# A change to a kernel

A Trainium2 kernel in Tile. Each change is traced through the code before it is run; then its result is given, and at the end why.

## The inputs

From the reference program:

~~~python
D_MODEL = 1024
BATCH = 1
SEQ = 1024
DEPTH = 1
CHUNK = 64
Q_BLOCK = 128
SB_HEADS = 8
SB_HEAD_DIM = 64
SB_WIDTH = SB_HEADS * SB_HEAD_DIM
HG_HEADS = 4
HG_HEAD_DIM = 128
HG_WIDTH = HG_HEADS * HG_HEAD_DIM
N_BRANCH = 2
D_FF = 4 * D_MODEL
IN_COLS = 3 * SB_WIDTH + 4 * HG_WIDTH + N_BRANCH * D_MODEL
EPS = 1e-6
kernel_name = "hybrid_stickbreak_hgrn2_gated_merge"
_drawn_inputs = setup_inputs
def setup_inputs(seed: int = 0) -> dict:
    key = jax.random.key(seed)
    ks = jax.random.split(key, 14)
    f32 = jnp.float32
    def nrm(k, shape, fan_in):
        return jax.random.normal(k, shape, f32) * (fan_in ** -0.5)
    return {
        "x": jax.random.normal(ks[0], (BATCH, SEQ, D_MODEL), f32),
        "norm1_g": 1.0 + 0.05 * jax.random.normal(ks[1], (DEPTH, D_MODEL), f32),
        "w_in": nrm(ks[2], (DEPTH, D_MODEL, IN_COLS), D_MODEL),
        "b_gate": 0.05 * jax.random.normal(ks[3], (DEPTH, N_BRANCH * D_MODEL), f32),
        "lb_logits": 0.5 * jax.random.normal(ks[4], (DEPTH + 1, HG_WIDTH), f32),
        "hg_norm_g": 1.0 + 0.05 * jax.random.normal(ks[5], (DEPTH, HG_WIDTH), f32),
        "w_o_sb": nrm(ks[6], (DEPTH, SB_WIDTH, D_MODEL), SB_WIDTH),
        "w_o_hg": nrm(ks[7], (DEPTH, HG_WIDTH, D_MODEL), HG_WIDTH),
        "w_out": nrm(ks[8], (DEPTH, D_MODEL, D_MODEL), D_MODEL),
        "norm2_g": 1.0 + 0.05 * jax.random.normal(ks[9], (DEPTH, D_MODEL), f32),
        "w_ff1": nrm(ks[10], (DEPTH, D_MODEL, D_FF), D_MODEL),
        "w_ff2": nrm(ks[11], (DEPTH, D_FF, D_MODEL), D_FF),
        "final_g": 1.0 + 0.05 * jax.random.normal(ks[12], (D_MODEL,), f32),
    }
def setup_inputs(seed=0):
    import zlib
    import numpy as np
    out = dict(_drawn_inputs(seed))
    spreads = {}
    factors = {'b_gate': 6.422, 'lb_logits': 2.921, 'hg_norm_g': 3.533}
    for name, (base, spread) in spreads.items():
        noise = np.random.default_rng([zlib.crc32(name.encode()), seed]).standard_normal(out[name].shape)
        drawn = base * np.exp(spread * noise) if base else spread * noise
        out[name] = __import__('jax').numpy.asarray(drawn.astype(out[name].dtype))
    for name, factor in factors.items():
        out[name] = (out[name] * factor).astype(out[name].dtype)
    return out
~~~

## The kernel

This version passes the check below. Parts that the changes do not touch are left out, as marked.

~~~python
from collections import deque
from contextlib import ExitStack
import concourse.bass as bass
import concourse.tile as tile
from concourse import mybir
from concourse._compat import with_exitstack
from concourse.masks import make_identity
F32 = mybir.dt.float32
F32R = mybir.dt.float32r
I32 = mybir.dt.int32
U8 = mybir.dt.uint8
AF = mybir.ActivationFunctionType
# ... lines 13 to 50 left out
):
# ... lines 52 to 75 left out
    def half(name, dt=F32):
# ... lines 77 to 84 left out
    lanes = {"main": Lane(), "fill": Lane()}
    cur = ["main"]
    def after(ins, earlier):
        if earlier is not None and earlier.ins is not ins.ins:
            tc.add_manual_dep(ins.ins, earlier.ins.name, NOSYNC, reason="issue order")
        return ins
# ... lines 91 to 99 left out
    def pe(ins):
        lane = lanes[cur[0]]
        for g in lane.gates:
            after(ins, g)
# ... lines 104 to 110 left out
    def load(dst, src):
        last_load[0] = after(nc.sync.dma_start(dst, src), last_load[0])
    last_lo, attended, silu = [None], [None], [None]
    turns = {"on": False, "act": None, "dve": None}
    def in_turn(engine, ins):
        if turns["on"]:
            after(ins, turns[engine])
# ... lines 118 to 120 left out
    def hi_copy(dst, src):
        hi_last[0] = after(in_turn("act", nc.scalar.copy(dst, src)), hi_behind[0])
    def lo_sub(dst, src, hi):
        return in_turn(
            "dve",
            nc.vector.tensor_tensor(out=dst, in0=src, in1=hi.bitcast(F32), op=ALU.subtract),
        )
    def hi_lo(h, l, src):
        hi_copy(h, src)
        return lo_sub(l, src, h)
# ... lines 131 to 176 left out
    def lower_bounds():
# ... lines 178 to 180 left out
        for j in range(2):
            nc.vector.tensor_tensor(
# ... lines 183 to 185 left out
                op=ALU.subtract,
# ... lines 187 to 220 left out
    def token_rstd(src, name, scr):
        ssq = small.tile([P, 1], F32, tag="ssq1", name=f"{name}_ss", bufs=4)
        in_turn(
            "act", after(nc.scalar.activation(scr, src, AF.Square, accum_out=ssq), last_evac[0])
        )
        return inv_rms(ssq, 1, 1.0 / D, name)
    class Acts:
        def __init__(self, name):
            self.name = name
            self.t = {}
        def make(self, half, kp):
            self.t[half, kp] = (
                slot(f"{self.name}h{half}{kp}", F32R),
                slot(f"{self.name}l{half}{kp}", F32R),
            )
            return self.t[half, kp]
        def mov(self, kt, half):
            h, l = self.t[half, kt // 2]
            c = (kt % 2) * 512
            return h[:, c : c + 512], l[:, c : c + 512]
        def stat(self, kt, tb):
# ... lines 242 to 248 stand in the diff
                banks[kt] = bank(f"xnt{half}{kt}_{b0}")[:, 0 : n * P]
            open_block("main")
            transpose(
                banks[kt][:, b * P : (b + 1) * P],
                xt[4 * half + b0 + b][:, kt * P : (kt + 1) * P],
            )
        ahead = 6 if between else 0
        for kt in range(ahead):
            turn_block(kt, 0)
        if between:
            between()
        for kt in range(KT):
            hi, lo = acts.t.get((half, kt // 2)) or acts.make(half, kt // 2)
            cs = slice(kt % 2 * 512 + b0 * P, kt % 2 * 512 + (b0 + n) * P)
# ... lines 263 to 268 stand in the diff
            in_turn(
                "dve",
                nc.vector.scalar_tensor_tensor(
                    out=lo[:, cs],
                    in0=pb,
                    scalar=g,
                    in1=hi[:, cs].bitcast(F32),
                    op0=ALU.mult,
                    op1=ALU.subtract,
                ),
            )
    class Quads:
        def __init__(self):
            self.raw, self.hl, self.s1 = {}, {}, []
        @staticmethod
        def part(t, pr, n):
            return t.rearrange("p (k t) -> p k t", k=2)[:, :, pr * P : (pr + n) * P]
        def fill(self, q, b0, src, name):
            for kp in range(KT // 2):
                if b0 == 0:
                    self.raw[q, kp] = slot(f"{name}q{q}{kp}")
                pb = bank(f"{name}t{q}{b0}{kp}")
                open_block("fill")
                for j in range(2):
                    for b in range(2):
                        kt, c = 2 * kp + j, 2 * j + b
                        transpose(
                            pb[:, c * P : (c + 1) * P],
                            src[4 * q + b0 + b][:, kt * P : (kt + 1) * P],
                        )
                last_evac[0] = after(
                    nc.scalar.copy(
                        self.part(self.raw[q, kp], b0, 2), pb.rearrange("p (k t) -> p k t", k=2)
                    ),
                    last_evac[0],
                )
                if q == 0:
                    self.split(1 + kp // 2, kp % 2, self.raw[q, kp], b0, 2)
        def split(self, i, kp, src, pr=0, n=4):
            if (i, kp) not in self.hl:
                self.hl[i, kp] = tuple(slot(f"sq{n_}{i}{kp}", F32R) for n_ in "hl")
            h, l = (self.part(t, pr, n) for t in self.hl[i, kp])
            self.last_lo = hi_lo(h, l, self.part(src, pr, n))
        def sums(self, pr, n, first=True, then=True):
            r = self.raw
            def tt(out, a, b, op):
                after(
                    nc.vector.tensor_tensor(
                        out=self.part(out, pr, n),
                        in0=self.part(a, pr, n),
                        in1=self.part(b, pr, n),
                        op=op,
                    ),
                    self.last_lo,
                )
            for kp in range(2):
                if pr == 0 and first:
                    self.s1.append(slot(f"sq1{kp}"))
                if first:
                    tt(self.s1[kp], r[1, kp], r[1, kp + 2], ALU.add)
                    tt(r[1, kp], r[0, kp], r[1, kp], ALU.subtract)
                    tt(r[0, kp], self.s1[kp], r[0, kp], ALU.subtract)
            for kp in range(2):
                if then:
                    tt(r[0, kp + 2], r[0, kp + 2], r[0, kp], ALU.subtract)
        def sum_form(self, i):
# ... lines 335 to 342 left out
            for kp in range(2):
                self.split(i, kp, src[kp])
# ... lines 345 to 348 left out
    class Unit:
        late = False
        roomy = ()
# ... lines 352 to 359 left out
        def load(self, upto=None):
            self.raw = self.raw or []
            for i, dmas in list(enumerate(self.pieces))[len(self.raw) : upto]:
                if i in self.roomy:
                    r = slot(f"{self.name}r{i}")
                else:
                    r = wpool.tile([P, 1024], F32, tag="raw", name=f"{self.name}r{i}")
                for lo_c, n, src in dmas:
                    kt = src.shape[1]
                    dst = r.rearrange("p (k c) -> p k c", k=kt)
                    load(dst[:, :, lo_c : lo_c + n], src)
                self.raw.append(r)
        def split(self, upto=None):
            self.load(upto)
            self.hl = self.hl or []
            for i, r in list(enumerate(self.raw))[len(self.hl) : upto]:
                if self.wide:
                    h = slot(f"{self.name}h{i}", F32R)
                    l = slot(f"{self.name}l{i}", F32R)
                else:
                    h = wpool.tile([P, 1024], F32R, tag="whi", name=f"{self.name}h{i}")
                    l = wpool.tile([P, 1024], F32R, tag="wlo", name=f"{self.name}l{i}")
                lo = after(after(hi_lo(h, l, r), last_lo[0]), attended[0])
                if self.name == "wf1":
                    after(lo, silu[0])
                self.hl.append((h, l))
# ... lines 386 to 391 left out
    class Stream:
        def __init__(self, eager=False):
            self.eager = eager
            self.jobs = []
            self.pos = 0
            self.gen = None
        def add(self, units, body):
            self.jobs.append((units, body))
            return len(self.jobs)
        def _start(self):
            units, body = self.jobs[self.pos]
            for u in units:
                u.split()
# ... lines 405 to 407 left out
        def prefetch(self):
            nxt = []
            for us, _ in self.jobs[self.pos + 1 :]:
# ... lines 411 to 413 left out
            if nxt:
                nxt[0].split()
# ... lines 416 to 418 left out
        def step(self):
            if self.gen is None:
                if self.pos >= len(self.jobs):
                    return False
                self._start()
            open_block("fill")
# ... lines 425 to 428 left out
        def advance(self, n, upto):
            for _ in range(n):
                if self.pos >= upto or not self.step():
                    return
        def finish(self, upto):
            while self.pos < upto:
                if not self.step():
                    return
    st, front = Stream(), Stream()
# ... lines 438 to 441 left out
    def proj_half(ps, hl, mov, nk, half, wcol=lambda k: k * P, ts=slice(0, 512)):
        wh, wl = hl
        for kt in range(nk):
            c = wcol(kt)
            xh, xl = (t[:, ts] for t in mov(kt, half))
            three(ps, wh[:, c : c + P], wl[:, c : c + P], xh, xl, kt == 0, kt == nk - 1)
            if kt % 2 == 1:
                yield
    def proj_jobs(group, acts):
        def body():
            for half in range(2):
                for name, unit, ep in group:
                    ps = bank(f"{name}_{half}")
                    yield from proj_half(ps, unit.hl[0], acts.mov, KT, half)
                    ep(ps, half)
        return st.add([u for _, u, _ in group], body)
    def token_steps(name, unit, acts, tbs, epilogue, lo_last=False):
        for tb in tbs:
            ps = bank(f"{name}_{tb}")[:, 0:256]
            for lo in (False, True) if lo_last else (None,):
                for kt in range(KT):
                    sh, sl = acts.stat(kt, tb)
                    wh, wl = unit.hl[kt // 4]
                    cs = slice((kt % 4) * 256, (kt % 4 + 1) * 256)
                    if lo is None:
                        three(ps, sh, sl, wh[:, cs], wl[:, cs], kt == 0, kt == KT - 1)
                        if kt == 3:
                            yield
                    elif lo:
                        matmul(ps, sh, wl[:, cs], start=False, stop=kt == KT - 1)
                    else:
                        matmul(ps, sh, wh[:, cs], start=kt == 0, stop=False)
                        matmul(ps, sl, wh[:, cs], start=False, stop=False)
                if lo is False:
                    yield
            epilogue(ps, tb)
            yield
# ... lines 479 to 495 left out
    xn = Acts("xn")
    def first_norms(tbs):
        (l, lc), (r, rc) = halves()
        means = {}
        for tb in tbs:
# ... lines 501 to 511 left out
        for tb in tbs:
# ... lines 513 to 521 left out
        for part in range(2):
            u_qk0.split(part)
    def norm1(tbs):
        for tb in tbs:
# ... lines 526 to 547 left out
    def v_split(h):
        r = vraw.pop(h)
        nc.vector.tensor_tensor(out=r[:, 0:512], in0=r[:, 512:], in1=r[:, 0:512], op=ALU.subtract)
        vt[h] = slot(f"V{h}", F32R)
        V = vt[h].rearrange("p (t s d) -> p t s d", s=2, d=DHS)
        hi_lo(V[:, :, 0, :], V[:, :, 1, :], r[:, 0:512].rearrange("p (t d) -> p t d", d=DHS))
    def v_stat(h, tb):
        return vt[h][:, tb * P : (tb + 1) * P]
    def qk_epilogue(h):
        def ep(ps, half):
# ... lines 558 to 564 left out
            last_lo[0] = lo_sub(QL[0:64, cs], ps[0:64], QH[0:64, cs])
# ... lines 566 to 571 left out
    class FirstUnit(Unit):
        def load(self, upto=None):
            if self.raw is None:
                r = wpool.tile([P, 1024], F32, tag="raw", name=f"{self.name}r0")
                dst = r.rearrange("p (k c) -> p k c", k=KT)
                for ks in (slice(0, 4), slice(4, 8)):
                    for c, n, src in self.pieces[0]:
                        load(dst[:, ks, c : c + n], src[:, ks])
                self.raw = [r]
                self.hl = [
                    tuple(
                        wpool.tile([P, 1024], F32R, tag=n, name=f"{self.name}{n}")
                        for n in ("whi", "wlo")
                    )
                ]
        def split(self, part=None):
            if part is None:
                return
            cs = slice(part * 512, (part + 1) * 512)
            (h, l), r = self.hl[0], self.raw[0]
            hi_lo(h[:, cs], l[:, cs], r[:, cs])
    class ValuePair:
        STAT = {1: (0, 0), 2: (0, 4), 4: (1, 4)}
        def __init__(self):
            self.raw, self.hl, self.form = {}, {}, {}
            self.X, self.p4, self.u2, self.u3, self.Y = {}, {}, {}, {}, {}
        def load(self, b, kp):
            i, j = int(b[0]) - 1, int(b[1]) - 1
            c0 = (C_V, C_I)[j]
            r = slot(f"vi{b}{kp}")
            r0 = i * 512 + kp * 256
            load(
                r.rearrange("p (k c) -> p k c", k=2),
# ... lines 605 to 619 stand in the diff
                if m < 3:
                    hl = tuple(slot(f"vi{n}{m}{kp}", F32R) for n in "hl")
                else:
                    hl = tuple(
                        wpool.tile([P, 1024], F32R, tag=t, name=f"vi{t}{m}{kp}")
                        for t in ("whi", "wlo")
                    )
                hi_lo(*hl, self.raw[self.WEIGHT[m], kp])
                self.hl[m, kp] = hl
        def stat(self, m, k, tb):
            if m in self.STAT:
                half_, k0 = self.STAT[m]
                return xn.stat(k0 + k, 4 * half_ + tb)
            c = (k % 2) * 512 + tb * P
            return tuple(t[:, c : c + P] for t in self.form[m, k // 2])
        def steps(self, m, banks, start):
            for k in range(4):
                wh, wl = (t[:, (k % 2) * 512 : (k % 2 + 1) * 512] for t in self.hl[m, k // 2])
                for tb, ps in banks.items():
                    three(ps, *self.stat(m, k, tb), wh, wl, start and k == 0, k == 3, True)
                    if len(banks) > 1 and tb % 2 == 1:
                        yield
                if len(banks) == 1 and k % 2 == 1:
                    yield
        def product(self, m, banks, start):
            open_block("fill")
            for _ in self.steps(m, banks, start):
                open_block("fill")
        def p1(self, tb):
            self.X[tb] = bank(f"viX{tb}")
            yield from self.steps(1, {tb: self.X[tb]}, True)
        def p2(self, tb):
            v = half(f"v1{tb}")
            nc.scalar.copy(v, self.X[tb])
            Z = bank(f"viZ{tb}")
            yield from self.steps(2, {tb: Z}, True)
            nc.vector.tensor_tensor(out=v, in0=v, in1=Z, op=ALU.add)
            self.store(vrows, 1, 0, tb, v)
        def store(self, rows_, first, half_, tb, v):
            r0 = first + half_ * 512 + tb * P
            nc.gpsimd.dma_start(rows_[r0 : r0 + P, :], v)
        def x4(self):
            banks = {tb: bank(f"viP{tb}") for tb in range(4)}
            self.product(4, banks, True)
            for tb in range(4):
                self.p4[tb] = half(f"vp4{tb}")
                nc.scalar.copy(self.p4[tb], banks[tb])
        def x6(self):
            self.product(6, self.X, False)
            for tb in range(4):
# ... lines 670 to 672 left out
                nc.scalar.copy(self.u2[tb], self.X[tb])
        def x7(self):
            self.product(7, self.X, False)
            for tb in range(4):
                self.u3[tb] = half(f"vu3{tb}")
                nc.scalar.copy(self.u3[tb], self.X[tb])
# ... lines 679 to 683 left out
            self.product(5, self.Y, True)
            for tb in range(4):
                v = self.u3[tb]
                nc.vector.tensor_tensor(out=v, in0=v, in1=self.Y[tb], op=ALU.add)
                self.store(irows, 0, 1, tb, v)
        def y3(self):
            self.product(3, self.Y, False)
            for tb in range(4):
                v = self.u2[tb]
                nc.vector.tensor_tensor(out=v, in0=v, in1=self.Y[tb], op=ALU.add)
                self.store(irows, 0, 0, tb, v)
    irows = dram("irows", [T, HGW])
    vi = ValuePair()
    def first_job():
        name, u_qk, ep = qk_item(0)
        u_qk.__class__ = FirstUnit
        def body():
            for half_, parts in enumerate((((0, 2), (2, 2)), ((0, 4),))):
                ps = bank(f"{name}_{half_}")
                for b0, n in parts:
                    ts = slice(b0 * P, (b0 + n) * P)
                    yield from proj_half(ps[:, ts], u_qk.hl[0], xn.mov, KT, half_, ts=ts)
# ... lines 706 to 714 stand in the diff
    def qk_job(h):
        j_qk[h] = proj_jobs([qk_item(h)], xn)
    for h in range(1, 5):
        qk_job(h)
    early = {}
    formd = {(m, kp): dram(f"form{m}{kp}", [P, 2, T]) for m in (3, 5, 6, 7) for kp in range(2)}
    def early_whole(half_, j):
# ... lines 722 to 728 stand in the diff
            hi_lo(*vi.form[m, kp], r)
            for i, t in enumerate(vi.form[m, kp]):
                nc.gpsimd.dma_start(formd[m, kp][:, i, :], t.bitcast(F32))
    def early_op(out, a, b, op):
        for kp in range(2):
            nc.vector.tensor_tensor(
                out=early[out + (kp,)],
                in0=early[a + (kp,)], in1=early[b + (kp,)], op=op,
            )
    def early_at(key):
        return (early[key + (kp,)] for kp in range(2))
    QB_ORDER = (7, 0, 6, 1, 5, 2, 4, 3)
    items = [(h, qb) for h in range(NHS) for qb in QB_ORDER]
    zs, wTt, seen = {}, {}, {}
    lastsel, turn_lo = [None], [None]
    def scores(h, qb):
        open_block("main")
        nk = (qb + 1) * P
        QH, QL, KS = qk[h]
        rm = slot_n(f"rm{h}_{qb}", nk)
        step = 320 if nk == 640 else 512
        for s0 in range(0, nk, step):
# ... lines 751 to 767 left out
    nc.gpsimd.affine_select(
        out=above, in_=above, pattern=[[1, P]], compare_op=ALU.is_ge, fill=0.0, base=0,
# ... lines 770 to 774 left out
    def weights(h, qb):
# ... lines 776 to 779 left out
        for i, (a, b) in enumerate(parts):
# ... lines 781 to 789 left out
            if i == 1 or (qb == 5 and h in (2,)):
                after(sc, turn_lo[0])
    def turn(h, qb, between):
# ... lines 793 to 812 left out
        for i, (th, tl) in order[::-1] if qb == NT - 1 else order:
# ... lines 814 to 816 left out
            if qb == NT - 1 and i == 0:
                between()
# ... lines 819 to 824 left out
            hi_last[0] = after(
# ... lines 826 to 831 left out
            turn_lo[0] = in_turn(
                "dve",
                nc.vector.scalar_tensor_tensor(
                    out=tl[:, 0:n, qs], in0=src, scalar=-1.0,
                    in1=th[:, 0:n, qs].bitcast(F32), op0=ALU.add, op1=ALU.subtract,
# ... lines 837 to 841 left out
    def values(h, qc):
# ... lines 843 to 860 left out
        nc.scalar.copy(tmp[r : r + DHS, :], po[other : other + DHS, :])
# ... lines 862 to 903 left out
    def hg_job(h, key):
# ... lines 905 to 909 left out
        j_hg[h] = proj_jobs([(f"pj{key}{h}", u, ep(h))], xn)
# ... lines 911 to 916 left out
    def make_masks():
# ... lines 918 to 937 left out
        nc.vector.tensor_tensor(out=m_odd, in0=m_gt, in1=m_odd, op=ALU.subtract)
# ... lines 939 to 943 left out
    def hg_levels(h):
# ... lines 945 to 956 left out
        def pairs_of(name, n, *products):
# ... lines 958 to 960 left out
            after(hi_lo(h_, l_, t), turn_lo[0] if "sd0" in name else None)
# ... lines 962 to 983 left out
        yield
        for l in range(7):
# ... lines 986 to 988 left out
            if l <= 2:
                sums = sums_of(pairs)
# ... lines 991 to 1014 left out
            for half_, cs in halves():
# ... lines 1016 to 1020 left out
            if l == 0:
                for i, cs in halves():
                    mul(chunks(sc[:, cs]), chunks(sums[i]), over_chunks(ident))
            elif l == 1:
                lay(masks[0], sums[0], 1)
            elif l == 2:
                for m, S in zip(masks[-2:], sums):
# ... lines 1028 to 1030 left out
            elif l < 5:
                for half_, cs in halves():
                    nc.vector.copy_predicated(
                        chunks(sc[:, cs]), over_chunks(masks[l - 1]), chunks(banks[half_])
                    )
            else:
                for i, b in enumerate(blocks):
                    src = S[0:H].rearrange("p (c b t) -> p c b t", c=NT, t=H)[:, :, i, :]
                    nc.scalar.copy(chunks(sc)[b : b + H, :, b + H : b + 2 * H], src)
            yield
    def hg_tail(h):
# ... lines 1042 to 1046 left out
        for half in range(2):
# ... lines 1048 to 1052 left out
            nc.scalar.copy(ktk[:, half * 512 : half * 512 + n * P], pk[:, : n * P])
        yield
        open_block("main")
        for half in range(2):
# ... lines 1057 to 1076 left out
        yield
        ons = []
        for half in range(2):
# ... lines 1080 to 1095 left out
            yield
        for half, cs in halves():
# ... lines 1098 to 1110 left out
            yield
        ohg[h] = g
    class Split:
# ... lines 1114 to 1116 left out
        def put(self, i, src, behind=None):
            h, l = slot(f"{self.name}h{i}", F32R), slot(f"{self.name}l{i}", F32R)
            after(hi_lo(h, l, src), behind)
            self.t[i] = (h, l)
        def mov(self, kt, half):
            h, l = self.t[kt]
# ... lines 1123 to 1128 left out
    def sub(out, a, b):
        return nc.vector.tensor_tensor(out=out, in0=a, in1=b, op=ALU.subtract)
# ... lines 1131 to 1138 left out
    def out_weight_sums():
        b11, b12, b21, b22 = (out_block(i, j) for i in range(2) for j in range(2))
        plain = ((1, b11), (3, b12), (2, b22), (4, b21))
        summed = ((1, b12), (3, b22), (2, tw[1]), (4, tw[2]))
        for op, ways in ((ALU.bypass, plain), (ALU.add, summed)):
            for i, src in ways:
                for r in range(4):
                    rs = slice(r * P, (r + 1) * P)
                    after(nc.gpsimd.dma_start(tw[i][rs], src[rs], accum_op=op), lastsel[0])
                    yield
    def gate_bias(which, cb):
        return prm[:, BG + which * KT + cb : BG + which * KT + cb + 1]
    def gate_cols(which, cb):
        c0 = (C_GA, C_GB)[which] + cb * P
        return slice(c0, c0 + P)
    class RawUnit(Unit):
        late = True
        def __init__(self, cb):
            dmas = [
                [(0, P, W_IN[:, gate_cols(w, cb)].rearrange("(k p) c -> p k c", p=P))]
                for w in range(2)
            ]
            super().__init__(f"wga{cb}", dmas)
        def split(self):
            if self.hl is not None:
                return
            self.load()
            ra, rb = self.raw
# ... lines 1167 to 1174 stand in the diff
            if len(self.hl) == 1:
                t = slot(f"{self.name}t", F32R)
# ... lines 1177 to 1182 stand in the diff
            wh, wl = u.hl[wt]
            for k in range(4):
                c = (w0 + k) * P
                xh, xl = xn.mov(k0 + k, half_)
                three(
                    ps, wh[:, c : c + P], wl[:, c : c + P], xh, xl, start and k == 0, k == 3, True
                )
                if k % 2 == 1:
                    yield
        def body():
            p1, p14, g1 = (half(f"{n}_{cb}") for n in ("p1", "p14", "g1"))
            ps, p4 = bank(f"pga{cb}"), bank(f"pgq{cb}")
            if cb >= 6:
                load_g1(cb - 6)
            yield from steps_of(ps, 0, 0, 0, 0, True)
            hi_behind[0] = nc.scalar.copy(p1, ps)
            nc.scalar.dma_start(pd[cb][:, 0, :], p1)
            if cb == 0:
                u.split_t()
            st.prefetch()
            hi_behind[0] = None
            yield from steps_of(p4, 1, 0, 1, 4, True)
            add(p14, p1, p4)
            nc.gpsimd.dma_start(pd[cb][:, 1, :], p14)
            yield from steps_of(ps, 0, 4, 0, 4, False)
# ... lines 1208 to 1211 left out
        return st.add([u], body)
# ... lines 1213 to 1217 left out
    def sum_forms():
        yield from range(7)
        for i, m in enumerate((6, 5, 7, 3)):
            for kp in range(2):
# ... lines 1222 to 1224 left out
                yield
# ... lines 1226 to 1228 left out
        yield from range(8)
        gp[0].split()
    def sb_job(cp):
        src = W_OSB[:, cp * 256 : (cp + 1) * 256].rearrange("(k p) c -> p k c", p=P)
        unit = Unit(f"wo0{cp}", [[(0, 256, src)]])
        def body():
            if cp == 0:
                side.append(sum_forms())
            for j in range(2):
# ... lines 1238 to 1241 left out
                for i, cs in halves():
# ... lines 1243 to 1245 left out
                    ):
                        next(side[0], None)
                        yield
# ... lines 1249 to 1251 left out
                    else:
                        y = half(f"ys{cb}")
                        nc.scalar.copy(y, ps)
                        nc.scalar.dma_start(yd[cb][:, i, :], y)
        return st.add([unit], body)
# ... lines 1257 to 1271 left out
    class GatePair:
        def __init__(self, cb):
            self.cb = cb
        def load(self):
            cb = self.cb
            self.raw = [
                wpool.tile([P, 1024], F32, tag="raw", name=f"wg{cb}r{i}") for i in range(2)
            ]
            for i, s_, which in ((0, 0, 0), (0, 1, 1), (1, 1, 1)):
                load(
                    self.raw[i][:, s_ * 512 : (s_ + 1) * 512].rearrange("p (k c) -> p k c", k=4),
                    W_IN[i * 512 : (i + 1) * 512, gate_cols(which, cb)].rearrange(
                        "(k p) c -> p k c", p=P
                    ),
                )
            self.wo = half(f"wor{cb}")
            load(
                self.wo.rearrange("p (k c) -> p k c", k=4),
                W_OHG[:, cb * P : (cb + 1) * P].rearrange("(k p) c -> p k c", p=P),
            )
# ... lines 1292 to 1296 left out
        def split(self, behind=None):
            cb = self.cb
            r0, r1 = self.raw
            s0, s1 = slice(0, 512), slice(512, 1024)
            sub(r0[:, s0], r0[:, s1], r0[:, s0])
            sub(r1[:, s0], r1[:, s1], r0[:, s0])
            h, l = (
                wpool.tile([P, 1024], F32R, tag=t, name=f"{t}g{cb}") for t in ("whi", "wlo")
            )
            after(hi_lo(h, l, r1), behind)
            self.w = {6: (h[:, s0], l[:, s0]), 3: (h[:, s1], l[:, s1])}
            sub(r0[:, s1], r1[:, s1], r0[:, s1])
            h, l = (slot(f"tg{n}{cb}", F32R) for n in "hl")
            after(hi_lo(h, l, r0), behind)
            self.w.update({5: (h[:, s0], l[:, s0]), 7: (h[:, s1], l[:, s1])})
            h, l = (half(f"wo{n}{cb}", F32R) for n in "hl")
            hi_lo(h, l, self.wo)
            self.hg = h, l
        def product(self, i, ps, start):
            open_block("fill")
# ... lines 1317 to 1322 left out
        def hg_product(self, i):
            open_block("fill")
# ... lines 1325 to 1338 left out
        def x7(self):
            self.product(7, self.X, False)
            p1, p14 = self.p[:, 0:512], self.p[:, 512:1024]
            add(p1, p1, self.Y)
            add(p1, p1, self.X)
            add(p14, p14, self.X)
            self.gate(p1, 1)
            self.gate(p14, 0)
        def late_half(self):
            ps = self.hg_product(1)
            p1, p14, y = self.p[:, 0:512], self.p[:, 512:1024], self.y[:, 512:1024]
            mul(y, y, p14)
            mul(p1, p1, ps)
            add(y, y, p1)
# ... lines 1353 to 1363 left out
        def out(self, i, y):
            kp, j = self.cb // 2, self.cb % 2
            if i == 0:
                if (0, kp) not in mgs.t:
                    mgs.make(0, kp)
                hi_lo(*(t[:, j * 512 : (j + 1) * 512] for t in mgs.t[0, kp]), y)
# ... lines 1370 to 1375 left out
            if i == 1:
                s1 = half(f"fs1{self.cb}")
                sub(s1, a21, a22)
                put("a", a22)
                sub(a21, a11, a21)
                put("3", a21)
                sub(a11, s1, a11)
# ... lines 1383 to 1389 left out
    def gates():
        for v, n, m in zip(gates_in, gates_in[1:] + [None], gates_in[2:] + [None] * 2):
# ... lines 1392 to 1394 left out
            if n:
                n.split(v.u2_sum)
# ... lines 1397 to 1399 left out
            else:
                out_form["11"].split(1)
                last_lo[0] = v.u2_sum
                out_form["11"].split()
# ... lines 1404 to 1411 left out
    def norm2_token(tb):
# ... lines 1413 to 1415 left out
        sums = []
        for i, cs in enumerate(cuts):
            ssq = small.tile([P, 1], F32, tag="ssq1", name=f"n2_{tb}_ss{i}", bufs=4)
            after(
# ... lines 1420 to 1424 left out
            sums.append(ssq)
        r = inv_rms(sums, 1, 1.0 / D, f"n2_{tb}")
        yield
# ... lines 1428 to 1435 left out
        after(nc.gpsimd.dma_start(hd[tb], hres[tb]), last_power[0])
# ... lines 1437 to 1441 left out
    def out_ask(n, roomy=()):
        if n not in out_form:
            src = tw[int(n)] if len(n) == 1 else out_block(int(n[0]) - 1, int(n[1]) - 1)
            out_form[n] = out_unit(n, src)
            out_form[n].roomy = roomy
            out_form[n].load()
    def out_operands(w=(), m=(), behind=False):
        for n in w:
            out_ask(n)
            out_form[n].split()
        for n in m:
# ... lines 1453 to 1460 left out
            def split(n=n, raw=raw):
                for (h, l), r in zip(merged[n], raw):
                    hi_lo(h, l, r)
            if behind:
                return split
            split()
    def out_product(ps, a, w, tb, start):
        open_block("fill")
# ... lines 1469 to 1479 left out
    def out_start():
        merged["11"] = [mgs.t[0, kp] for kp in range(2)]
        merged["12"] = [mgs.t[0, kp] for kp in range(2, 4)]
        for tb in range(NT):
            hres.append(slot(f"h{tb}"))
        for tb in range(4):
# ... lines 1486 to 1489 left out
            for ins in (
                nc.scalar.activation(hres[tb][:, right], oW[tb], AF.Identity, scale=-1.0),
                nc.scalar.copy(hres[tb][:, left], oW[tb]),
# ... lines 1493 to 1506 left out
        for tb in range(4):
# ... lines 1508 to 1515 left out
        for tb in range(4):
# ... lines 1517 to 1519 left out
            turn_dve(sub(h, h, oX[tb]))
            nc.gpsimd.dma_start(hres[tb], X[rows(tb), :], accum_op=ALU.add)
# ... lines 1522 to 1526 left out
        for tb in range(4):
            out_product(oX[tb], "3", "3", tb, False)
            h = hres[tb][:, right]
            turn_dve(sub(h, h, oX[tb]))
# ... lines 1531 to 1536 left out
        for tb in range(4):
            u = pairs[tb % 2]
            (u.split if tb < 2 else u.sums)()
# ... lines 1540 to 1542 left out
            nc.gpsimd.dma_start(hres[4 + tb], X[rows(4 + tb), :], accum_op=ALU.add)
# ... lines 1544 to 1560 left out
    class UpPair:
        def __init__(self, j):
            self.j = j
        def load(self):
            self.raw = []
            for i in range(2):
                if self.j < 3:
                    r = slot(f"w1_{self.j}r{i}")
                else:
                    r = wpool.tile([P, 1024], F32, tag="raw", name=f"w1_{self.j}r{i}")
                r = r.rearrange("p (k c) -> p k c", k=4)
                src = W_F1[i * 512 : (i + 1) * 512, self.j * 256 : (self.j + 1) * 256]
                load(r, src.rearrange("(k p) c -> p k c", p=P))
                self.raw.append(r)
        def split(self):
            self.split_b11()
            self.split_b2()
        def split_b11(self):
            j = self.j
            r0 = self.raw[0]
            if j == 3:
                c_ = slot(f"b11{j}", F32R).rearrange("p (n k c) -> p n k c", n=2, k=4)
                c_h, c_l = c_[:, 0], c_[:, 1]
            else:
                c_h, c_l = (
                    half(f"b11{n}{j}", F32R).rearrange("p (k c) -> p k c", k=4) for n in "hl"
                )
            hi_lo(c_h, c_l, r0[:, :, 0:P])
            self.w = {1: (c_h, c_l)}
        def split_b2(self):
# ... lines 1591 to 1599 left out
            lo = hi_lo(d_h, d_l, r1)
# ... lines 1601 to 1603 left out
        def sums(self):
            r0, r1 = self.raw
            b11, b12, b21, b22 = (r[:, :, c : c + P] for r in (r0, r1) for c in (0, P))
            sub(b11, b12, b11)
            sub(b12, b22, b12)
            sub(b22, b22, b11)
            sub(b21, b21, b22)
        def sum_hi(self, i):
# ... lines 1612 to 1617 left out
            return nc.scalar.copy(h, self.raw[i])
# ... lines 1619 to 1624 left out
        def product(self, i, ps, start, stop=False, c0=0, n=512, ks=range(4)):
            open_block("fill")
# ... lines 1627 to 1635 left out
        def w1(self, c0=0, n=512):
            if c0 == 0:
                self.W = bank(f"pW{self.j}")
                self.p1 = half(f"p1_{self.j}")
            self.product(1, self.W, c0 == 0, False, c0, n)
            if c0 + n == 512:
                last_evac[0] = nc.scalar.copy(self.p1, self.W)
# ... lines 1643 to 1648 left out
        def x6(self):
# ... lines 1650 to 1652 left out
            add(self.u2, self.p1, self.X)
# ... lines 1654 to 1656 left out
        def x7(self):
            self.product(7, self.X, False)
            self.a22 = half(f"a22_{self.j}")
            add(self.a22, self.p1, self.X)
# ... lines 1661 to 1663 left out
        def x4(self):
            self.product(4, self.X, False, True)
            add(self.p1, self.p1, self.X)
            self.s12 = slot(f"s12_{self.j}")
            add(self.s12[:, 0:512], self.a11, self.a22)
            relu_square(self.p1, self.p1)
        def x4_end(self):
            add(self.s12[:, 512:1024], self.p1, self.a22)
            self.put(1, self.s12, 2)
            sub(self.p1, self.p1, self.a11)
            self.put(6, self.p1)
# ... lines 1675 to 1678 left out
        def y3_end(self):
# ... lines 1680 to 1682 left out
            sub(self.u2, self.u2, self.a22)
            self.put(7, self.u2)
    pairs = [UpPair(j) for j in range(NPAIR)]
    def prepare(j):
        if j < NPAIR:
            u = pairs[j]
            u.load()
            u.split()
            u.sums()
# ... lines 1692 to 1760 left out
    def finish_tokens(tb, earlier=None, scaled=False):
# ... lines 1762 to 1771 left out
        ):
            if tb % 2 == 1 and n == 0 or scaled:
                nc.scalar.mul(y[:, cs], hres[tb][:, cs], r)
            else:
                after(
# ... lines 1777 to 1791 left out
    def down_load(i):
# ... lines 1793 to 1795 left out
        s_, raw = {}, {}
        for m, b0, b1, _ in GROUPS[gi]:
            for q in (b0, b1):
# ... lines 1799 to 1801 left out
                    t = wpool.tile([P, 1024], F32, tag="raw", name=f"w2_{i}{q}")
# ... lines 1803 to 1813 left out
    def down_split(i):
# ... lines 1815 to 1817 left out
        s_, raw = din.pop(i)
        ops[i] = []
        for n_, (m, b0, b1, sign) in enumerate(GROUPS[gi]):
            tag = f"{m}_{c}"
            src = raw[b0]
            if b1 is not None:
                src = raw["12" if m == 3 else b1]
                (add if sign > 0 else sub)(src, raw[b0], raw[b1])
# ... lines 1826 to 1833 left out
            after(hi_lo(th, tl, src), behind)
            sh, sl = (two_rows(slot(f"s{n}{tag}", F32R)) for n in "hl")
            after(hi_lo(sh, sl, s_[m]), behind)
            ops[i].append((m, sh, sl, th, tl))
    def down_products(c, tb, m, sh, sl, th, tl, c0=0, n=512, first=0, last=NCH - 1):
        open_block("fill")
# ... lines 1840 to 1847 left out
    def land(m, tb, part=slice(0, 512)):
        for q, sign in LANDS[m]:
# ... lines 1850 to 1852 left out
            ins = (add if sign > 0 else sub)(h[:, cs], h[:, cs], pmb[m, tb][:, part])
# ... lines 1854 to 1888 left out
                for tb in (0, 1) if i == 0 else (i + 1,):
                    hres[tb] = slot(f"hb{tb}")
                    load(hres[tb], hd[in_half(tb)])
            if gi == 1 and c == 0:
                gfb[0] = slot("gf")
                load(gfb[0], final_g.partition_broadcast(P))
            if last and c < 4:
                half_ssq(2 * c, 0)
                half_ssq(2 * c, 1)
                finish_tokens(2 * c)
                half_ssq(2 * c + 1, 0)
                mul(hres[2 * c + 1][:, 0:512], hres[2 * c + 1][:, 0:512], gfb[0][:, 0:512])
    for tb in (0, 1):
        load_x(tb)
    load_vectors(0, 1)
    u_qk0.load()
    vi.load("11", 0)
    load_x(2)
    vi.load("11", 1)
    load_x(3)
    vi.load("21", 0)
    load_x(4)
# ... lines 1911 to 1916 stand in the diff
    open_block("main")
    keep_warm(3)
    norm_transpose(xn, 0, 0, 2, lambda: keep_warm(2))
    front.advance(4, 1)
    vi.split(1)
    norm1((2, 3))
    front.advance(4, 1)
# ... lines 1924 to 1965 stand in the diff
    v_split(0)
    scores(*items[1])
    st.jobs[1][0][0].split()
    vi.y3()
    n_fill = 9 * 6 + 2 * 7 + 2 * 9
    n_first = 0
    ready = deque()
    wsums = out_weight_sums()
    done = 0
    for i, it in enumerate(items):
        if i + 1 < len(items):
            weights(*items[i + 1])
        if i + 2 < len(items):
            st.finish(j_qk[items[min(i + 4, len(items) - 1)][0]])
            scores(*items[i + 2])
        if i % 2 == 1:
            next(wsums, None)
        ahead = it[0] + 1
        if ahead < NHS and i % NHS in (2, 5):
            (v_load if i % NHS == 2 else v_split)(ahead)
        want = n_first + (i + 1) * (n_fill - n_first) // len(items)
        st.advance(want - done, j_first_hg)
        done = want
        before = ready.popleft() if ready else None
        def between():
            if before:
                values(*before)
        r = turn(*it, between)
        if i == len(items) - 2:
            attended[0] = turn_lo[0]
        if it[1] != NT - 1:
            between()
# ... lines 1998 to 2002 left out
    st.finish(j_first_hg)
    FILL = (4.5, 3.0, 2.6, 2.65, 3.6)
    owed, tails = 0.0, 0
    for h in range(NHG + 1):
# ... lines 2007 to 2012 left out
        while going:
            going = False
            for g in (lev, tail):
                if next(g, StopIteration) is not StopIteration:
                    going = True
                    owed += FILL[h]
                    st.advance(int(owed), upto)
                    owed -= int(owed)
                    if h == NHG:
                        tails += 1
                        if tails == 4:
                            st.finish(j_sb[3])
# ... lines 2025 to 2027 left out
        if h + 1 < NHG:
            st.finish(j_hg[h + 1])
# ... lines 2030 to 2032 left out
    st.finish(j_sb[3])
# ... lines 2034 to 2047 left out
    for tb in range(NT):
# ... lines 2049 to 2052 left out
        if tb in (4, 6):
            turns["on"] = tb == 4
            hn.fill(0, tb - 4, hsrc, "hn")
# ... lines 2056 to 2059 left out
    hn.fill(1, 0, hsrc, "hn")
# ... lines 2061 to 2063 left out
    hn.sums(0, 2, then=False)
    hn.fill(1, 2, hsrc, "hn")
# ... lines 2066 to 2068 left out
    for u in first:
        last_evac[0] = after(u.sum_hi(1), last_evac[0])
    hn.sums(2, 2, then=False)
    first[0].sum_lo(1)
    hn.sum_form(6)
    after(first[1].sum_lo(1), hn.last_lo)
# ... lines 2075 to 2080 left out
    after(first[1].sum_lo(0), hn.last_lo)
# ... lines 2082 to 2086 left out
    hn.sums(0, 4, first=False)
    hn.sum_form(4)
    hn.sum_form(3)
    after(pairs[2].split_b2(), hn.last_lo)
    pairs[2].sums()
# ... lines 2092 to 2098 left out
def kernel(**inputs):
# ... lines 2100 to 2102 left out
    from concourse import mybir as _mybir
    from concourse.bass_utils import run_bass_kernel_spmd as _run
# ... lines 2105 to 2122 left out
~~~

## The check

Each version is built for the chip and then run in the instruction-level simulator with its race detector on. The run must end, and the outputs must be finite and agree with the reference within bounds. A version can fail by a data race, a semaphore race, a deadlock, NaN or inf, wrong values, a read of memory that it has not written, or a refusal by the build. The simulator fills memory that was never written with NaN and refuses most reads of bytes that still belong to an earlier tile. Tile gives a tile its slot at its first write; tiles of one tag take their slots in the order in which the code first writes them, while other ready work may be reordered; a deadlock over slots is found when the kernel is built.

## Change 1, to the kernel above

~~~diff
--- before.py
+++ after.py
@@ -242,7 +242,7 @@
             h, l = self.t[tb // 4, kt // 2]
             c = (kt % 2) * 512 + (tb % 4) * P
             return h[:, c : c + P], l[:, c : c + P]
-    def norm_transpose(acts, half, b0, n, between=None):
+    def norm_transpose(acts, half, b0, n, between=None, fill=None):
         banks = {}
         def turn_block(kt, b):
             if kt not in banks:
@@ -263,6 +263,8 @@
             for b in range(n):
                 if b > 0 or kt >= ahead:
                     turn_block(kt, b)
+            if fill and kt < 6:
+                fill()
             pb = banks[kt]
             g = prm[:, G1 + kt : G1 + kt + 1]
             in_turn("act", nc.scalar.activation(hi[:, cs], pb, AF.Identity, scale=g))
@@ -605,15 +607,12 @@
                 W_IN[r0 : r0 + 256, c0 : c0 + 512].rearrange("(k p) c -> p k c", p=P),
             )
             self.raw[b, kp] = r
-        def sums(self):
-            def sub_(out, x, y):
-                nc.vector.tensor_tensor(out=out, in0=x, in1=y, op=ALU.subtract)
+        def minus(self, out, x, y):
             for kp in range(2):
-                b11, b12, b21, b22 = (self.raw[b, kp] for b in ("11", "12", "21", "22"))
-                sub_(b11, b12, b11)
-                sub_(b12, b22, b12)
-                sub_(b22, b22, b11)
-                sub_(b21, b21, b22)
+                nc.vector.tensor_tensor(
+                    out=self.raw[out, kp], in0=self.raw[x, kp], in1=self.raw[y, kp],
+                    op=ALU.subtract,
+                )
         WEIGHT = {1: "11", 2: "21", 3: "22", 4: "21", 5: "11", 6: "22", 7: "12"}
         def split(self, m):
             for kp in range(2):
@@ -706,9 +705,11 @@
                     if b0 + n == 4:
                         ep(ps, half_)
                     if half_ == 0:
-                        for p in (vi.p1, vi.p2):
-                            for tb in range(b0, b0 + n):
-                                yield from p(tb)
+                        for tb in range(b0, b0 + n):
+                            yield from vi.p1(tb)
+                if half_ == 0:
+                    for tb in range(4):
+                        yield from vi.p2(tb)
         return front.add([u_qk], body), u_qk
     j_first, u_qk0 = first_job()
     j_qk = {0: 0}
@@ -722,7 +723,8 @@
         for kp in range(2):
             h, l = (t.bitcast(F32) for t in xn.t[half_, 2 * j + kp])
             early[half_, j, kp] = t = slot(f"xw{half_}{j}{kp}")
-            nc.vector.tensor_tensor(out=t, in0=h, in1=l, op=ALU.add)
+            nc.scalar.copy(t, h)
+            nc.gpsimd.dma_start(t, l, accum_op=ALU.add)
     def early_form(m, *src):
         for kp, r in enumerate(src):
             vi.form[m, kp] = tuple(slot(f"ef{n}{m}{kp}", F32R) for n in "hl")
@@ -1167,8 +1169,7 @@
             h, l = (
                 wpool.tile([P, 1024], F32R, tag=t, name=f"{self.name}{t}") for t in ("whi", "wlo")
             )
-            hi_lo(h, l, ra)
-            sub(rb, ra, rb)
+            after(sub(rb, ra, rb), after(hi_lo(h, l, ra), last_lo[0]))
             sub(rb[:, 512:], rb[:, 512:], rb[:, 0:512])
             self.hl = [(h, l)]
         def split_t(self):
@@ -1177,6 +1178,8 @@
                 self.hl.append((t[:, 0:512], t[:, 512:]))
                 hi_lo(*self.hl[1], self.raw[1][:, 512:])
     raw_units = [RawUnit(cb) for cb in range(KT)]
+    for u in raw_units[:2]:
+        u.roomy = (1,)
     def raw_job(cb):
         u = raw_units[cb]
         def steps_of(ps, wt, w0, half_, k0, start):
@@ -1911,6 +1914,7 @@
     vi.load("21", 1)
     for tb in range(5, NT):
         load_x(tb)
+    st.jobs[0][0][0].load()
     load_vectors(1, 6)
     turns["on"] = True
     first_norms((0, 1))
@@ -1924,42 +1928,44 @@
     norm_transpose(xn, 0, 2, 2)
     vi.split(2)
     norm1(range(4, NT))
-    front.advance(12, 1)
-    norm_transpose(xn, 1, 0, 4)
+    front.advance(10, 1)
+    st.jobs[0][0][0].split()
+    norm_transpose(xn, 1, 0, 4, None, lambda: front.advance(1, 1))
     turns["on"] = False
     for kp in range(2):
         for b in ("12", "22"):
             vi.load(b, kp)
-    st.jobs[0][0][0].load()
     turn_vectors(1, 6)
     lower_bounds()
     first_row()
-    front.advance(4, 1)
-    vi.sums()
-    front.finish(j_first)
+    vi.minus("11", "12", "11")
     for half_, j in ((1, 0), (1, 1), (0, 0)):
         early_whole(half_, j)
+    front.finish(j_first)
+    vi.minus("12", "22", "12")
+    vi.minus("22", "22", "11")
+    vi.minus("21", "21", "22")
+    vi.split(4)
+    st.finish(j_qk[1])
     early_op((1, 1), (1, 0), (1, 1), ALU.add)
-    st.finish(j_qk[1])
-    vi.split(4)
+    early_op((1, 0), (0, 0), (1, 0), ALU.subtract)
     vi.x4()
-    early_op((1, 0), (0, 0), (1, 0), ALU.subtract)
     early_op((0, 0), (1, 1), (0, 0), ALU.subtract)
     early_form(6, *early_at((0, 0)))
     vi.split(6)
+    early_form(7, *early_at((1, 0)))
     vi.x6()
-    early_form(7, *early_at((1, 0)))
     early_whole(0, 1)
+    vi.split(7)
     early_op((0, 1), (0, 1), (0, 0), ALU.subtract)
-    vi.split(7)
+    early_form(5, *early_at((1, 1)))
     vi.x7()
-    early_form(5, *early_at((1, 1)))
     vi.split(5)
     v_load(0)
     for kp in range(2):
         vi.load("22", kp)
+    early_form(3, *early_at((0, 1)))
     vi.y5()
-    early_form(3, *early_at((0, 1)))
     vi.split(3)
     scores(*items[0])
     weights(*items[0])
~~~

### Trace

1. The diff in order:
   - `norm_transpose` gains `fill`, called after the transposes of bank `kt` for `kt < 6`.
   - `vi.sums` becomes `minus`, one block over two `kp` slots.
   - The first job runs `p1` for each part and all four `p2` afterwards (banks `viX`, `viZ`).
   - `early_whole` changes from a VectorE add to a ScalarE copy plus an accumulating gpsimd DMA into slot `xw`.
   - `RawUnit.split` gets order edges.
   - Raw units 0 and 1 put raw tile 1 in a `slot` instead of tag `raw`.
   - The load and split of head 1's Q/K unit move earlier (tags `raw`, `whi`, `wlo`).
   - The top-level calls for weights, forms and `st.finish` are reordered.

2. Does the fill run ahead of its data? Steps are counted by yields.
   - `proj_half` with `KT` = 8 yields at kt 1, 3, 5, 7, so 4. `p1` and `p2` with one bank yield at k 1 and 3, so 2 each.
   - `advance(4)`: steps 1-4, projection of tokens 0-1. The next `advance(4)`: steps 5-8, `p1(0)` and `p1(1)`.
   - `advance(10)`: steps 9-12 are the projection of blocks 2-3, 13-16 are `p1(2)` and `p1(3)`, 17-18 are `p2(0)`.
   - Six fills: 19-20 `p2(1)`, 21-22 `p2(2)`, 23-24 `p2(3)`.
   
   The 24th step stops at the last yield of `p2(3)`. The half-1 projection starts at step 25, in `front.finish`, after `norm_transpose(xn, 1, 0, 4, ...)`. No half-1 operand is read before it is written.

3. Do the half-0 operands exist? `p2` uses `STAT[2] = (0, 4)`, so `xn.stat(4 + k, tb)` with tb 0 to 3, all in half 0. Both half-0 transposes come before `advance(10)`. `vi.split(2)` also precedes it, so `hl[2, kp]` is there for `p2(0)`. The tail of `p2(3)` (add and store to `vrows`) is emitted in `front.finish`. Closed.

4. PSUM banks during the fill. Live banks are `viX0` to `viX3` (4), one `viZ`, and the current transposed bank.
   - The Q/K bank of half 0 gets its epilogue at step 13.
   - First trip: bank `xnt10` is transposed, then step 19 adds the old `viZ0`, copies X1 and opens `viZ1`. That is 4 + 1 + 1, plus `viZ0` until its add: 7 of 8.
   - Middle trip, kt 2: `xnt12`, then the `viZ1` add and `viZ2`; again 7.
   - Last trip, kt 7: no fill; `viZ3` remains for its add.
   
   The adds and copies that free these banks depend on nothing later. `turn_block` reopens the "main" block on every call, so the lane returns after a fill.

5. Do two groups share a bank during this? `viZ` and `viX` each own a whole bank, and the transposes have their own. The X accumulation restarts only at `x6` with `start` False, as before; no other group's start flag hits bank X in between.

6. The weight combinations. Old order per kp: b11 = b12−b11, b12 = b22−b12, b22 = b22−b11, b21 = b21−b22. New calls: `minus("11","12","11")`, `minus("12","22","12")`, `minus("22","22","11")`, `minus("21","21","22")`. The formulas and their order are the same. `split(1)` and `split(2)` read "11" and "21" earlier. `split(4)` follows the "21" step. "22" is reloaded only after `split(6)`, and `split(3)` wants the plain block. Values hold.

7. The form combinations.
   - (1,1) = (1,0)+(1,1), then (1,0) = (0,0)−(1,0), then (0,0) = (1,1)−(0,0), all in the old order.
   - `early_form(7)` reads (1,0) after its last change and `early_form(5)` reads (1,1).
   - `early_form(3)` reads (0,1) after its subtraction.
   
   Each form precedes its product.

8. The new DMA: `nc.scalar.copy(t, h)`, then `nc.gpsimd.dma_start(t, l, accum_op=ALU.add)`.
   - Legality: the Trainium skill's DMA page ties accumulate to GpSimd-issued transfers, which this is. Both operands are fp32 views in SBUF, so no cast and no PSUM.
   - The same page warns that an accumulating DMA beside another access of the same bytes loses writes. The accesses of `t` are the copy, the DMA, and then `early_op` and `early_form`. Tile tracks read and write hazards on the tile and waits on each. The destination names each element once.
   - Value: h + l in fp32 is what VectorE computed.
   
   `l` is written over all 512 token columns of both halves before this. Closed.

9. Tag order on `whi` and `wlo`. First writes are qk0, qk1, 4_0, 4_1, 6_0 and so on, before and after. What changes is that `vi.split(4)` is emitted before the matmuls of `st.finish(j_qk[1])` that release qk1. With two buffers, 4_1 would wait for those matmuls. Do they wait on 4_1 in turn? They read qk1's tiles and `xn` only. The contents of `open_block` and its gates are left out, and a gate on `hi_last` would matter. The kept code gives a parallel: `vi.split(3)` (two tiles) and `st.jobs[1][0][0].split()` (a third) come before `vi.y3()`, whose matmuls release the first two. That arrangement also holds three tiles ahead of their readers, and it builds. No printed line forms a cycle.

10. The earlier load and split of head 1. The load comes after x 7 in the sync chain. Its `raw` tile is the second of that tag; if there were one buffer, it would await qk0's split in `first_norms`, which needs only x 0-1, vector group 0 and qk0's own weights, loaded before it. The split joins the `in_turn` chains behind `norm1` and ahead of the transposes. It depends on that load only, and every edge points back in program order.

11. `slot` pressure. `early_form(7)` is now emitted before `x6`, so up to four more slots are asked for while form 6 is live. Were slots short, form 7 would wait for `x6`'s matmuls, which need `form[6]`, `hl[6]` and the X banks, none of them form 7. The same holds for form 5 before `x7` and form 3 before `y5`. Two roomy raw tiles add 4 KiB per partition each while live. The slot count and pool sizes are left out, so no total can be formed.

12. `RawUnit.split`: `after` returns its instruction, so `sub(rb, ra, rb)` follows the low subtraction of `ra`, which follows `last_lo[0]`. All are VectorE instructions, and `last_lo[0]` is earlier in the code. `rb` is loaded into its slot by `Unit.load`, which has the `roomy` branch, and index 1 matches `self.raw[1]`.

13. Weighing: indices, values and data order all close. The riskiest new access is the accumulating DMA into `xw`, closed by Tile's tracking of `t` between copy, DMA and `early_op`. What remains is a build-time slot deadlock from the earlier forms, the roomy tiles or the moved `split(4)`, in lines not printed. The forecast is a pass.

Verdict before the run: it passes the check (chance of passing: 77 in 100).

### Result

The version passed the check. It also gave the right result on a Trainium2 chip.

## Why change 1 passed

A near version read memory that it had not written, or went out of bounds:

~~~text
RuntimeError: Attempt to read data for sbuf tensor xnh13_622 (id: 92) accessed memory that's potentially conflicting with
  - n1scr3_321 (line 66, id: 58)
~~~

From that version to this one:

~~~diff
--- before.py
+++ after.py
@@ -264,5 +264,5 @@
                 if b > 0 or kt >= ahead:
                     turn_block(kt, b)
-            if fill:
+            if fill and kt < 6:
                 fill()
             pb = banks[kt]
@@ -1929,5 +1929,5 @@
     vi.split(2)
     norm1(range(4, NT))
-    front.advance(12, 1)
+    front.advance(10, 1)
     st.jobs[0][0][0].split()
     norm_transpose(xn, 1, 0, 4, None, lambda: front.advance(1, 1))
~~~

The riskiest place is the filler inside `norm_transpose(xn, 1, 0, 4, ...)`. It advances the first job, whose half-1 projection reads the tiles this call is writing. Each `fill()` stands before the hi and lo writes of its own `kt`.

The code's yield counts decide it. Half 0 has 24 steps: two projections of 4, four `p1` of 2 and four `p2` of 2. Here 4 + 4 + 10 + 6 = 24, so the last fill stops at the final yield of `p2(3)`. The half-1 projection starts in `front.finish(j_first)`, after all eight `kt` are written.

The near version ran 4 + 4 + 12 + 8 = 28 steps. Steps 25 to 28 were the half-1 projection, at `kt` 4, 5, 6 and 7. The first three read pairs 0-1, 2-3 and 4-5, already written. Step 28 read `kt` 6 and 7 before the writes of `kt` 7. That pair is `xnh13`, the tile in the message, and its unwritten part still belonged to `n1scr3`. By the same count, `if fill and kt < 6` or `front.advance(10, 1)` alone would stop the fills at step 26, whose reads are already written; together they stop them at step 24. The rule that most reads of bytes that still belong to an earlier tile are refused is the check's; the message shows it applied.

The trace in hindsight. Step 2 decided it: its 24 steps recount exactly and place the half-1 projection after the transposes. It relies on one yield per `step()`, whose body is partly left out; the near version's `xnh13` fits that count. Step 9 assumed "With two buffers" and left the gates open, step 10 used unprinted vector-load lines, and step 11 could form no slot total. The build settles those three doubts: the moved `split(4)`, the earlier forms and the roomy tiles cause no slot deadlock. The chip's right result supports step 8 on the copy followed by the accumulating DMA into `xw`.

To carry over. When a generator's steps are interleaved with the loop that writes its later operands, count its yields through every `advance` and fill, and compare each step's reads with what that loop iteration has already written.
